# A change to a kernel

A Trainium2 kernel in raw Bass for eight cores. Each change is traced through the code before it is run; then its result is given, and at the end why.

## The inputs

From the reference program:

~~~python
D_MODEL = 1024
BATCH = 8
SEQ = 4096
DEPTH = 1
GRID_W = 64
CTX_LEN = 256
D_SSD = D_MODEL
SSD_HEADDIM = 64
SSD_HEADS = D_SSD // SSD_HEADDIM
SSD_GROUPS = 4
SSD_HEADS_PER_GROUP = SSD_HEADS // SSD_GROUPS
SSD_STATE = 128
CONV_W = 5
CHUNK = 128
CONV_DIM = D_SSD + 2 * SSD_GROUPS * SSD_STATE
D_FOURIER = D_MODEL // 2
FOURIER_GROUPS = 4
FOURIER_CH = D_FOURIER // FOURIER_GROUPS
D_MIX = D_SSD + D_FOURIER
D_PROJ = D_SSD + CONV_DIM + 2 * SSD_HEADS + D_FOURIER
N_EXPERT_GROUPS = 4
EXPERTS_PER_GROUP = 8
N_EXPERTS = N_EXPERT_GROUPS * EXPERTS_PER_GROUP
TOP_K_INNER = 2
D_EXPERT = D_MODEL // 2
EXPERT_BLOCK = 128
EPS = 1e-6
def setup_inputs(seed: int = 0) -> dict:
    key = jax.random.key(seed)
    ks = jax.random.split(key, 26)
    f32 = jnp.float32
    def nrm(k, shape, scale):
        return jax.random.normal(k, shape, f32) * scale
    def gain(k, shape):
        return 1.0 + 0.05 * jax.random.normal(k, shape, f32)
    dt0 = jnp.exp(jax.random.uniform(ks[10], (DEPTH, 2, SSD_HEADS), f32,
                                     math.log(1e-3), math.log(1e-1)))
    dt_bias = dt0 + jnp.log(-jnp.expm1(-dt0))
    a_log = jnp.log(jax.random.uniform(ks[11], (DEPTH, 2, SSD_HEADS), f32, 1.0, 16.0))
    return {
        'x': nrm(ks[0], (BATCH, SEQ, D_MODEL), 1.0),
        'c': nrm(ks[1], (BATCH, D_MODEL), 1.0),
        'ctx': nrm(ks[2], (BATCH, CTX_LEN, D_MODEL), 1.0),
        'c_ctx': nrm(ks[3], (D_MODEL,), 1.0),
        'w_mod': nrm(ks[4], (DEPTH, D_MODEL, 6 * D_MODEL), D_MODEL ** -0.5),
        'b_mod': nrm(ks[5], (DEPTH, 6 * D_MODEL), 0.02),
        'norm1': gain(ks[6], (DEPTH, D_MODEL)),
        'w_in': nrm(ks[7], (DEPTH, D_MODEL, D_PROJ), D_MODEL ** -0.5),
        'conv_w': nrm(ks[8], (DEPTH, CONV_W, CONV_DIM), CONV_W ** -0.5),
        'conv_b': nrm(ks[9], (DEPTH, CONV_DIM), 0.02),
        'dt_bias': dt_bias,
        'a_log': a_log,
        'd_skip': gain(ks[12], (DEPTH, SSD_HEADS)),
        'ssd_norm': gain(ks[13], (DEPTH, D_SSD)),
        'w_four': nrm(ks[14], (DEPTH, FOURIER_GROUPS, FOURIER_CH, FOURIER_CH), FOURIER_CH ** -0.5),
        'w_out': nrm(ks[15], (DEPTH, D_MIX, D_MODEL), D_MIX ** -0.5),
        'norm2': gain(ks[16], (DEPTH, D_MODEL)),
        'w_rg': nrm(ks[17], (DEPTH, D_MODEL, N_EXPERT_GROUPS), D_MODEL ** -0.5),
        'b_rg': nrm(ks[18], (DEPTH, N_EXPERT_GROUPS), 0.01),
        'w_re': nrm(ks[19], (DEPTH, N_EXPERT_GROUPS, D_MODEL, EXPERTS_PER_GROUP), D_MODEL ** -0.5),
        'b_re': nrm(ks[20], (DEPTH, N_EXPERT_GROUPS, EXPERTS_PER_GROUP), 0.01),
        'w_eg': nrm(ks[21], (DEPTH, N_EXPERTS, D_MODEL, D_EXPERT), D_MODEL ** -0.5),
        'w_eu': nrm(ks[22], (DEPTH, N_EXPERTS, D_MODEL, D_EXPERT), D_MODEL ** -0.5),
        'w_ed': nrm(ks[23], (DEPTH, N_EXPERTS, D_EXPERT, D_MODEL), D_EXPERT ** -0.5),
        'final_norm': gain(ks[24], (D_MODEL,)),
    }
~~~

## The kernel

This version passes the check below. Parts that the changes do not touch are left out, as marked.

~~~python
import contextlib
import numpy as np
import ml_dtypes
import concourse.bass as bass
import concourse.mybir as mybir
from concourse.bass_utils import run_bass_kernel_spmd
F32 = mybir.dt.float32
BF16 = mybir.dt.bfloat16
ALU = mybir.AluOpType
AF = mybir.ActivationFunctionType
AX = mybir.AxisListType
D = 1024
KC = 8
# ... lines 14 to 16 left out
NT = T // 128
# ... lines 18 to 20 left out
def _consts():
# ... lines 22 to 32 left out
    c["cs"] = np.concatenate([np.cos(ang), -np.sin(ang)], axis=1).astype(np.float32).astype(ml_dtypes.bfloat16)
    n = (128 * np.arange(32)[None, :] + k[:, None]).astype(np.int64)
    kk = (512 * np.arange(8)[:, None] + np.arange(512)[None, :]).astype(np.int64)
    m = (n[None, :, :, None] * kk[:, None, None, :]) % 4096
    a = (2.0 * np.pi / 4096.0) * m.astype(np.float64)
    tab = np.stack([np.cos(a), np.sin(a)], axis=3)
    c["dft_tab"] = np.ascontiguousarray(tab.astype(np.float32).astype(ml_dtypes.bfloat16))
    return c
_CONSTS = None
def _get_consts():
    global _CONSTS
# ... lines 44 to 51 stand in the diff
PP_N1, PP_BMOD, PP_N2, PP_SN = 0, 8, 56, 64
ORTHO = 1.0 / float(np.sqrt(4096.0 * 128.0))
def build():
    nc = bass.Bass("TRN2", target_bir_lowering=False)
    def din(name, shape, dt=F32):
        return nc.dram_tensor(name, list(shape), dt, kind="ExternalInput").ap()
    def dtmp(name, shape, dt):
        return nc.dram_tensor(name, list(shape), dt).ap()
    x_d = din("x", [T, D])
    ctx_d = din("ctx", [TC, D])
    cvec_d = din("cvec", [128, KC, 2])
    w_mod_d = din("w_mod", [D, 6 * D])
    pp_d = din("pp", [128, 128])
    ident_f_d = din("ident_f", [128, 128])
    ident_b_d = din("ident_b", [128, 128], BF16)
    w_in_d = din("w_in", [D, DPROJ])
    cpar_d = din("cpar", [128, 16, 6])
    rbig_d = din("rbig", [128, 6, D])
    rp_d = din("rp", [128, 128])
    masks_d = din("masks", [128, 5, 128])
    w_four_d = din("w_four", [4, 128, 128])
    w_out_d = din("w_out", [1536, D])
    wr_d = din("wr", [128, KC, 36])
    w_eg_d = din("w_eg", [32, 128, KC, 512])
    w_eu_d = din("w_eu", [32, 128, KC, 512])
# ... lines 77 to 83 stand in the diff
    four_s = dtmp("four_s", [4, 128, T], BF16)
    x1_s = dtmp("x1_s", [T, D], F32)
# ... lines 86 to 93 stand in the diff
    bt_s = dtmp("bt_s", [TA, 512], BF16)
    y_s = dtmp("y_s", [T, 1024], F32)
    yb_s = dtmp("yb_s", [T, 1024], F32)
    w_in_v = w_in_d.rearrange("(kc p) n -> p kc n", p=128)
    w_mod_v = w_mod_d.rearrange("(kc p) n -> p kc n", p=128)
    xs_v = xs_s.rearrange("(i p) c -> p i c", p=128)
# ... lines 100 to 107 stand in the diff
        return scope[0].enter_context(nc.sbuf_tensor("sb_" + name, list(shape), dt))
    def sem(name):
        return stk.enter_context(nc.semaphore(name))
    @contextlib.contextmanager
    def region():
        prev = scope[0]
        with contextlib.ExitStack() as inner:
            scope[0] = inner
            yield
        scope[0] = prev
    with stk, nc.Block() as block:
        banks = [stk.enter_context(nc.psum_tensor("ps_bank%d" % i, [128, 512], F32)) for i in range(8)]
        psm, pst, psA = banks[0], banks[1:3], banks[3:7]
        ident_f = sb("ident_f", [128, 128])
        ident_b = sb("ident_b", [128, 128], BF16)
# ... lines 123 to 137 left out
        with region():
# ... lines 139 to 168 left out
            with region():
# ... lines 170 to 173 left out
                cbm = [[sb("cbm%d_%d" % (c, i), [128, 128], BF16) for i in range(2)] for c in range(4)]
                Rb = [[sb("Rb%d_%d" % (c, i), [128, 512]) for i in range(2)] for c in range(4)]
                Eb = [sb("Eb%d" % c, [128, 512]) for c in range(4)]
                MTb = [[sb("MTb%d_%d" % (c, i), [128, 512], BF16) for i in range(2)] for c in range(4)]
                tmpb = [[sb("tmpb%d_%d" % (c, i), [128, 256]) for i in range(2)] for c in range(4)]
                yout = [[sb("yout%d_%d" % (c, i), [128, 256]) for i in range(2)] for c in range(4)]
                xdb = [[sb("xdb%d_%d" % (c, i), [128, 256], BF16) for i in range(2)] for c in range(4)]
                xddb = [[sb("xddb%d_%d" % (c, i), [128, 256], BF16) for i in range(2)] for c in range(4)]
                h32 = [sb("h32_%d" % c, [128, 256]) for c in range(4)]
                h16 = [sb("h16_%d" % c, [128, 256], BF16) for c in range(4)]
# ... lines 184 to 190 stand in the diff
            with region():
                wz = sb("wz", [128, KC, 1024], BF16)
                wout = sb("wout", [128, 12, 1024], BF16)
# ... lines 194 to 225 left out
            OH = [sb("OH%d" % j, [128, NT, 32]) for j in range(2)]
            Asum = sb("Asum", [128, NT * 32])
            rank = sb("rank", [128, NT, 32])
# ... lines 229 to 254 stand in the diff
            yb2 = [sb("yb2_%d" % i, [128, D]) for i in range(NF)]
            x1f = [sb("x1f%d" % i, [128, D]) for i in range(NF)]
            of = [sb("of%d" % i, [128, D]) for i in range(2)]
# ... lines 258 to 272 left out
        def mod_sp(sp):
            sp.dma_start(out=ident_f[:, :], in_=ident_f_d[:, :]).then_inc(d_const, 16)
            sp.dma_start(out=ident_b[:, :], in_=ident_b_d[:, :]).then_inc(d_const, 16)
# ... lines 276 to 283 left out
        def mod_act(act):
            act.wait_ge(d_const, 64)
            act.activation(out=svec[:, :, :], in_=cvec[:, :, :], func=AF.Silu).then_inc(s_silu, 1)
# ... lines 287 to 290 left out
        def mod_pe(pe):
            pe.wait_ge(s_silu, 1)
            for blk in range(12):
                b = wm[blk % 2]
                pe.wait_ge(d_wm[blk % 2], 16 * (blk // 2 + 1))
                if blk >= 4:
# ... lines 297 to 300 left out
                    for kc in range(KC):
                        mm = pe.matmul(banks[1 + blk % 2][:, :], lhsT=svb[:, kc, :], rhs=b[:, kc, :], start=(kc == 0), stop=(kc == KC - 1))
                    mm.then_inc(s_modg, 1)
                for j in range(4):
                    cj = blk * 4 + j
                    for kc in range(KC):
                        mm = pe.matmul(psm[:, cj * 2:cj * 2 + 2], lhsT=b[:, kc, j * 128:(j + 1) * 128], rhs=svec[:, kc, :],
                                       start=(kc == 0), stop=(kc == KC - 1))
                mm.then_inc(s_modc, 1)
        def mod_dve(dve):
# ... lines 311 to 320 left out
            dve.tensor_tensor(out=modT[:, :, :], in0=psm[:, 0:96].rearrange("p (c two) -> p c two", two=2),
                              in1=pp[:, PP_BMOD:PP_BMOD + 48].unsqueeze(2).to_broadcast([128, 48, 2]), op=ALU.add).then_inc(s_g12, 1)
# ... lines 323 to 327 left out
        d_zero = sem("d_zero")
# ... lines 329 to 357 left out
        def norm1_pe(pe):
            for i in range(NTA):
                ptb = pst[i % 2][:, :].bitcast(BF16)
# ... lines 361 to 363 left out
                for kc in range(KC):
                    mm = pe.transpose(ptb[:, kc * 128:(kc + 1) * 128], xn[i % 2][:, kc * 128:(kc + 1) * 128], ident_b[:, :])
                mm.then_inc(s_ut_tr, 1)
        def norm1_dve(dve):
            dve.wait_ge(s_rs, 1)
            dve.reciprocal(out=rs[:, :], in_=rs[:, :]).then_inc(s_rs, 1)
            for i in range(NTA):
                which = 1 if i < 2 else 0
                dve.wait_ge(s_ut_tr, i + 1)
                if i >= 2:
                    dve.wait_ge(s_uT, i - 1)
# ... lines 375 to 381 stand in the diff
                pool.wait_ge(s_utm, i + 1)
                pool.tensor_tensor(out=uT[:, :, i * 128:(i + 1) * 128], in0=utmp[i % 2][:, :, :],
                                   in1=modT[:, 0:8, which:which + 1].to_broadcast([128, KC, 128]), op=ALU.add).then_inc(s_uT, 1)
# ... lines 385 to 389 left out
        d_cast = [sem("d_cast%d" % i) for i in range(4)]
        s_pre0, s_cmm, s_cev, s_tap, s_silu2 = sem("s_pre0"), sem("s_cmm"), sem("s_cev"), sem("s_tap"), sem("s_silu2")
# ... lines 392 to 398 stand in the diff
            for n in range(first, min(last, 96)):
                if n >= 4:
                    pool.wait_ge(d_cast[n % 4], 16 * (n // 4))
                pool.dma_start(out=cast_list[n][0], in_=cast_list[n][1]).then_inc(d_cast[n % 4], 16)
# ... lines 403 to 406 left out
        def conv_sp(sp):
# ... lines 408 to 410 left out
            for cc in range(16):
# ... lines 412 to 414 left out
                if cc < 12:
                    sp.wait_ge(s_ctk, 5 * cc + 5)
                    dst = xs_v[:, :, cc * 128:(cc + 1) * 128] if cc < 8 else bt_v[:, :, (cc - 8) * 128:(cc - 7) * 128]
                    sp.dma_start(out=dst, in_=tokb[:, :, :]).then_inc(d_tokb, 16)
# ... lines 419 to 435 left out
        def conv_pe(pe):
            for cc in range(16):
# ... lines 438 to 440 left out
                for tb in range(9):
# ... lines 442 to 445 left out
                    for kc in range(KC):
                        mm = pe.matmul(psA[g % 4][:, 0:n], lhsT=wb[:, kc, j * 128:(j + 1) * 128], rhs=uT[:, kc, tok0:tok0 + n],
                                       start=(kc == 0), stop=(kc == KC - 1))
                    mm.then_inc(s_cmm, 1)
                if cc < 12:
                    pe.wait_ge(s_silu2, 2 * cc + 2)
                    for gi in range(5):
# ... lines 453 to 455 left out
                        ptb = pst[q % 2][:, :].bitcast(BF16)
                        for i in range(8 * gi, min(8 * gi + 8, NTA)):
                            mm = pe.transpose(ptb[:, (i % 8) * 128:(i % 8 + 1) * 128], post[cc % 2][:, i * 128:(i + 1) * 128], ident_b[:, :])
# ... lines 459 to 461 left out
            for c3 in range(3):
                for i in range(16 * c3, min(16 * c3 + 16, NTA)):
                    for kc in range(KC):
                        mm = pe.matmul(psA[c3][:, (i % 16) * 32:(i % 16 + 1) * 32], lhsT=uT[:, kc, i * 128:(i + 1) * 128], rhs=wdt[:, kc, :],
# ... lines 466 to 476 left out
        def conv_act(act):
            act.wait_ge(s_pre0, 2)
            for cc in range(16):
# ... lines 480 to 482 left out
                for tb in range(9):
                    n, _, off = tb_span(tb)
# ... lines 485 to 555 left out
        def fproj_pe(pe):
            pe.wait_ge(d_wf, 16)
            for k in range(32):
# ... lines 559 to 562 left out
                for kc in range(KC):
                    mm = pe.matmul(psA[k % 4][:, :], lhsT=wf[:, kc, g * 128:(g + 1) * 128], rhs=uT[:, kc, tok0:tok0 + 512],
# ... lines 565 to 925 left out
        def out_pe(pe):
            pe.wait_ge(d_e2, 32)
            pe.wait_ge(d_e, 32)
            for n in range(NE):
# ... lines 930 to 937 left out
                for nb in range(2):
                    for c in range(2):
# ... lines 940 to 943 left out
                        for kc in range(KC):
                            mm = pe.matmul(banks[4 * c + 1 + nb][:, :], lhsT=uTt[c][:, kc, :], rhs=wz[:, kc, nb * 512:(nb + 1) * 512],
                                           start=(kc == 0), stop=(kc == KC - 1))
                        mm.then_inc(s_om[c], 1)
                for c in range(2):
                    pe.wait_ge(s_oa[c], oa(n, A_YZ))
                    pe.wait_ge(s_ov[c], ov(n, V_U))
                    ptb = banks[4 * c][:, :].bitcast(BF16)
                    for kc in range(KC):
                        mm = pe.transpose(ptb[:, kc * 128:(kc + 1) * 128], yzb[c][:, kc * 128:(kc + 1) * 128], ident_b[:, :])
                    mm.then_inc(s_om[c], 1)
                for nb in range(2):
                    for c in range(2):
                        i = 2 * n + c
                        pe.wait_ge(s_ov[c], ov(n, V_CAT))
                        for k in range(12):
                            lh = catT[c][:, k, :] if k < 8 else four_sb[:, k - 8, i * 128:(i + 1) * 128]
                            mm = pe.matmul(banks[4 * c + 1 + nb][:, :], lhsT=lh, rhs=wout[:, k, nb * 512:(nb + 1) * 512], start=(k == 0), stop=(k == 11))
                        mm.then_inc(s_om[c], 1)
                for h2 in range(2):
                    for c in range(2):
                        pe.wait_ge(s_op[c], op_(n, P_H))
                        for k4 in range(4):
                            kc = 4 * h2 + k4
                            mm = pe.transpose(banks[4 * c + 1 + h2][:, k4 * 128:(k4 + 1) * 128], hn[c][:, kc * 128:(kc + 1) * 128], ident_f[:, :])
                        mm.then_inc(s_om[c], 1)
                for c in range(2):
                    pe.wait_ge(s_oa[c], oa(n, A_HT))
                    pe.wait_ge(s_ov[c], ov(n, V_HT))
                    for kc in range(KC):
                        mm = pe.matmul(banks[4 * c + 3][:, 0:36], lhsT=hT32[c][:, kc, :], rhs=wr[:, kc, :], start=(kc == 0), stop=(kc == KC - 1))
# ... lines 975 to 1058 left out
        s_rt = sem("s_rt")
# ... lines 1060 to 1069 left out
        def route_dve(dve):
# ... lines 1071 to 1073 left out
            dve.tensor_tensor(out=r_lg[:, :, :], in0=lgall[:, :, 0:4], in1=rp[:, 80:84].unsqueeze(1).to_broadcast([128, NT, 4]), op=ALU.add).then_inc(s_rt, 1)
            dve.wait_ge(s_rt, 1)
            dve.tensor_reduce(out=r_mx[:, :], in_=r_lg[:, :, :], axis=AX.X, op=ALU.max).then_inc(s_rt, 1)
            dve.wait_ge(s_rt, 2)
            dve.tensor_tensor(out=r_eg[:, :, :], in0=r_lg[:, :, :], in1=bc(r_mx[:, :], 4), op=ALU.subtract).then_inc(s_rt, 1)
            dve.tensor_tensor(out=r_oh[:, :, :], in0=r_lg[:, :, :], in1=bc(r_mx[:, :], 4), op=ALU.is_equal).then_inc(s_rt, 1)
            dve.wait_ge(s_rt, 5)
            dve.tensor_reduce(out=r_sg[:, :], in_=r_eg[:, :, :], axis=AX.X, op=ALU.add).then_inc(s_rt, 1)
            dve.wait_ge(s_rt, 6)
            dve.reciprocal(out=r_sg[:, :], in_=r_sg[:, :]).then_inc(s_rt, 1)
            dve.tensor_tensor(out=r_le[:, :, :, :], in0=lgall[:, :, 4:36].rearrange("p t (g x) -> p t g x", x=8),
                              in1=rp[:, 84:116].rearrange("p (g x) -> p g x", x=8).unsqueeze(1).to_broadcast([128, NT, 4, 8]), op=ALU.add).then_inc(s_rt, 1)
            dve.wait_ge(s_rt, 8)
            dve.tensor_tensor(out=r_le[:, :, :, :], in0=r_le[:, :, :, :], in1=r_oh[:, :, :].unsqueeze(3).to_broadcast([128, NT, 4, 8]), op=ALU.mult).then_inc(s_rt, 1)
            dve.wait_ge(s_rt, 9)
            dve.tensor_reduce(out=r_sel[:, :, :], in_=r_le[:, :, :, :].rearrange("p t g x -> p t x g"), axis=AX.X, op=ALU.add).then_inc(s_rt, 1)
            dve.wait_ge(s_rt, 10)
            dve.tensor_reduce(out=r_m1[:, :], in_=r_sel[:, :, :], axis=AX.X, op=ALU.max).then_inc(s_rt, 1)
            dve.wait_ge(s_rt, 11)
            dve.tensor_tensor(out=r_o1[:, :, :], in0=r_sel[:, :, :], in1=bc(r_m1[:, :], 8), op=ALU.is_equal).then_inc(s_rt, 1)
            dve.wait_ge(s_rt, 12)
            dve.scalar_tensor_tensor(out=r_s2[:, :, :], in0=r_o1[:, :, :], scalar=-1.0e30, in1=r_sel[:, :, :], op0=ALU.mult, op1=ALU.add).then_inc(s_rt, 1)
            dve.wait_ge(s_rt, 13)
            dve.tensor_reduce(out=r_m2[:, :], in_=r_s2[:, :, :], axis=AX.X, op=ALU.max).then_inc(s_rt, 1)
            dve.wait_ge(s_rt, 14)
            dve.tensor_tensor(out=r_o2[:, :, :], in0=r_s2[:, :, :], in1=bc(r_m2[:, :], 8), op=ALU.is_equal).then_inc(s_rt, 1)
            dve.tensor_tensor(out=r_e2[:, :], in0=r_m2[:, :], in1=r_m1[:, :], op=ALU.subtract).then_inc(s_rt, 1)
            dve.wait_ge(s_rt, 17)
            dve.tensor_scalar(out=gates[:, 0, :], in0=r_e2[:, :], scalar1=1.0, scalar2=None, op0=ALU.add).then_inc(s_rt, 1)
# ... lines 1103 to 1105 left out
            dve.tensor_tensor(out=gates[:, 0, :], in0=gates[:, 0, :], in1=r_sg[:, :], op=ALU.mult).then_inc(s_rt, 1)
            dve.wait_ge(s_rt, 20)
            dve.tensor_tensor(out=gates[:, 1, :], in0=gates[:, 0, :], in1=r_e2[:, :], op=ALU.mult).then_inc(s_rt, 1)
            for j, o in enumerate((r_o1, r_o2)):
                dve.tensor_tensor(out=gx(OH[j]), in0=o[:, :, :].unsqueeze(2).to_broadcast([128, NT, 4, 8]),
                                  in1=r_oh[:, :, :].unsqueeze(3).to_broadcast([128, NT, 4, 8]), op=ALU.mult).then_inc(s_rt, 1)
            dve.wait_ge(s_rt, 23)
            dve.tensor_tensor(out=Asum[:, :], in0=OH[0][:, :, :].rearrange("p t e -> p (t e)"), in1=OH[1][:, :, :].rearrange("p t e -> p (t e)"),
                              op=ALU.add).then_inc(s_rt, 1)
# ... lines 1115 to 1119 left out
            for ti in range(1, NT):
                dve.wait_ge(s_rt, 32 + ti)
                dve.tensor_tensor(out=PTb[:, ti, :], in0=PTb[:, ti - 1, :], in1=TTb[:, ti - 1, :], op=ALU.add).then_inc(s_rt, 1)
            dve.wait_ge(s_rt, 64)
# ... lines 1124 to 1131 stand in the diff
            for ex in range(1, 32):
                dve.wait_ge(s_rt, 68 + ex)
                dve.tensor_tensor(out=sblk[:, ex:ex + 1], in0=sblk[:, ex - 1:ex], in1=nblk[:, ex - 1:ex], op=ALU.add).then_inc(s_rt, 1)
            dve.wait_ge(s_rt, 100)
# ... lines 1136 to 1307 stand in the diff
        d_fnb, s_fv, s_fp, s_fa = sem("d_fnb"), sem("s_fv"), sem("s_fp"), sem("s_fa")
        def final_sp(sp):
            sp.dma_start(out=fnb[:, :], in_=rbig_d[:, 2, :]).then_inc(d_fnb, 16)
# ... lines 1311 to 1322 left out
        def final_pool(pool):
            def gather(m):
                for j, t in enumerate((ya, yb2)):
                    pool.indirect_dma_start(out=t[m % NF][:, :], out_offset=None, in_=y_sorted[:, :],
                                            in_offset=bass.IndirectOffsetOnAxis(ap=sloti[:, j, m:m + 1], axis=0)).then_inc(d_ya[m % NF], 16)
            for m in range(NF - 1):
                gather(m)
            for i in range(NT):
# ... lines 1331 to 1337 left out
                pool.tensor_tensor(out=o1[:, :], in0=o1[:, :], in1=g12[:, 1, :], op=ALU.mult).then_inc(s_fp, 1)
                pool.wait_ge(s_fp, 2 * i + 1)
                pool.wait_ge(d_x1f[i % NF], 16 * (i // NF + 1))
                pool.tensor_tensor(out=o1[:, :], in0=o1[:, :], in1=x1f[i % NF][:, :], op=ALU.add).then_inc(s_fp, 1)
        def final_act(act):
            for i in range(NT):
                par = i % 2
                act.wait_ge(s_fp, 2 * i + 2)
                if i >= 2:
                    act.wait_ge(d_out[par], 16 * (i // 2))
                    act.wait_ge(s_fv, 4 * (i - 2) + 4)
                act.activation(out=of2[par][:, :], in_=of[par][:, :], func=AF.Square, accum_out=ssf[:, 2 * par:2 * par + 1]).then_inc(s_fa, 1)
# ... lines 1350 to 1352 left out
        def final_dve(dve):
            dve.wait_ge(d_fnb, 16)
            for i in range(NT):
                q, par = i % NF, i % 2
# ... lines 1357 to 1479 left out
def _prep_inputs(inputs, b):
# ... lines 1481 to 1517 left out
    wr = np.concatenate([g("w_rg")[0], g("w_re")[0].transpose(1, 0, 2).reshape(D, 32)], axis=1)
    m["wr"] = np.ascontiguousarray(wr.reshape(KC, 128, 36).transpose(1, 0, 2))
# ... lines 1520 to 1529 stand in the diff
    m["dft_tab"] = c["dft_tab"]
    m["rp"] = rp
    m["masks"] = np.ascontiguousarray(np.stack([c["m_le"], c["m_gt"], c["m_ge"], c["m_lt"], c["ones"]], axis=1))
    m["ident_f"] = c["ident_f"]
    m["ident_b"] = c["ident_b"]
    return m
def kernel(**inputs):
# ... lines 1537 to 1539 left out
    return np.stack([r["out"] for r in res.results], axis=0)
~~~

## The check

Each version is built for the chip and then run in the instruction-level simulator with its race detector on. The run must end, and the outputs must be finite and agree with the reference within bounds. A version can fail by a data race, a semaphore race, a deadlock, NaN or inf, wrong values, a read of memory that it has not written, or a refusal by the build. The simulator fills memory that was never written with NaN and refuses most reads of bytes that still belong to an earlier tile.

## Change 1, to the kernel above

~~~diff
--- before.py
+++ after.py
@@ -44,8 +44,11 @@
     if _CONSTS is None:
         _CONSTS = _consts()
     return _CONSTS
-BS = 512
-NB = 48
+BS = 128
+NB = 96
+NSTR = 4
+NPS = NB // NSTR
+SKIP = 8192.0
 NDT = NTA * 32
 I32 = mybir.dt.int32
 RP_DTB, RP_ALOG, RP_DSKIP = 0, 32, 64
@@ -77,7 +80,7 @@
     w_ed_d = din("w_ed", [32, 128, 4, D])
     cs_d = din("cs", [128, 256], BF16)
     dft_d = din("dft_tab", [8, 128, 32, 2, 512], BF16)
-    hc_d = din("hc", [128, 128])
+    hc_d = din("hc", [128, 136])
     zeros_d = din("zeros", [2048, D], BF16)
     out_d = nc.dram_tensor("out", [T, D], F32, kind="ExternalOutput").ap()
     f_s = dtmp("f_s", [4, 128, T], BF16)
@@ -86,8 +89,7 @@
     h_s = dtmp("h_s", [T, D], BF16)
     hs_sorted = dtmp("hs_sorted", [NB * BS, D], BF16)
     y_sorted = dtmp("y_sorted", [NB * BS, D], F32)
-    wgs = dtmp("wgs", [32 * 128, 4096], BF16)
-    wus = dtmp("wus", [32 * 128, 4096], BF16)
+    wgu = dtmp("wgu", [32 * 128, 8192], BF16)
     wds = dtmp("wds", [32 * 128, 4096], BF16)
     bc_s = dtmp("bc_s", [8, 128, TA], BF16)
     xs_s = dtmp("xs_s", [TA, 1024], BF16)
@@ -100,8 +102,6 @@
     bt_v = bt_s.rearrange("(i p) c -> p i c", p=128)
     four_v = four_s.rearrange("g p t -> p g t")
     y_v = [y_s.rearrange("(i p) c -> p i c", p=128), yb_s.rearrange("(i p) c -> p i c", p=128)]
-    hs_v = hs_sorted.rearrange("(b s p) d -> b p s d", s=4, p=128)
-    ys_v = y_sorted.rearrange("(b s p) d -> b p s d", s=4, p=128)
     stk = contextlib.ExitStack()
     scope = [stk]
     def sb(name, shape, dt=F32):
@@ -184,7 +184,7 @@
         gates = sb("gates", [128, 2, NT])
         sloti = sb("sloti", [128, 2, NT], I32)
         widx = sb("widx", [128, NB], I32)
-        hc = sb("hc", [128, 128])
+        hc = sb("hc", [128, 136])
         masksE = sb("masksE", [128, 2, 128])
         with region():
             lgall = sb("lgall", [128, NT, 36])
@@ -229,26 +229,26 @@
             TTb = sb("TTb", [128, NT, 32])
             PTb = sb("PTb", [128, NT, 32])
             cnt = sb("cnt", [128, 32])
-            cmpj = sb("cmpj", [128, 32, 16])
+            cmpj = sb("cmpj", [128, 32, 32])
             nblk = sb("nblk", [128, 32])
             sblk = sb("sblk", [128, 32])
             eblk = sb("eblk", [128, 32])
             cmpb = sb("cmpb", [128, NB, 32])
             ebf = sb("ebf", [128, NB])
+            same = sb("same", [128, NB])
             tmpr = sb("tmpr", [128, NT, 32])
             slotf = sb("slotf", [128, 2, NT])
-        NH = 4
+        NH, NY = 4, 4
         with region():
             hsb = [sb("hsb%d" % i, [128, D], BF16) for i in range(NH)]
-        with region():
-            Wg = [[sb("Wg%d_%d" % (c, i), [128, KC * 512], BF16) for i in range(2)] for c in range(2)]
-            Wu = [[sb("Wu%d_%d" % (c, i), [128, KC * 512], BF16) for i in range(2)] for c in range(2)]
-            Wd = [[sb("Wd%d_%d" % (c, i), [128, 4 * D], BF16) for i in range(2)] for c in range(2)]
-            hsblk = [[sb("hsblk%d_%d" % (c, i), [128, 4, D], BF16) for i in range(2)] for c in range(2)]
-            hTblk = [sb("hTblk%d" % c, [128, KC, BS], BF16) for c in range(2)]
-            actT = [sb("actT%d" % c, [128, 4, BS], BF16) for c in range(2)]
-            sgb = [[sb("sgb%d_%d" % (c, i), [128, 512]) for i in range(2)] for c in range(2)]
-            yblk = [[sb("yblk%d_%d" % (c, i), [128, D]) for i in range(2)] for c in range(2)]
+            Wgu = [sb("Wgu%d" % s, [128, 2 * KC * 512], BF16) for s in range(NSTR)]
+            Wd = [sb("Wd%d" % s, [128, 4 * D], BF16) for s in range(NSTR)]
+            hsblk = [sb("hsblk%d" % i, [128, D], BF16) for i in range(NH)]
+            hTb = [sb("hTx%d" % i, [128, KC, 128], BF16) for i in range(2)]
+            sgb = [sb("sgb%d" % i, [128, 512]) for i in range(2)]
+            actb = [sb("actb%d" % i, [128, 512], BF16) for i in range(2)]
+            actT = [sb("actT%d" % i, [128, 4, 128], BF16) for i in range(2)]
+            yblk = [sb("yblk%d" % i, [128, D]) for i in range(NY)]
         NF = 3
         with region():
             ya = [sb("ya%d" % i, [128, D]) for i in range(NF)]
@@ -375,7 +375,7 @@
                 dve.tensor_tensor(out=utmp[i % 2][:, :, :], in0=pst[i % 2][:, :].bitcast(BF16).rearrange("p (k t) -> p k t", k=KC),
                                   in1=scA[:, :, which:which + 1].to_broadcast([128, KC, 128]), op=ALU.mult).then_inc(s_utm, 1)
         def norm1_pool(pool):
-            for b in range(12):
+            for b in range(NB * BS // 2048):
                 pool.dma_start(out=hs_sorted[b * 2048:(b + 1) * 2048, :], in_=zeros_d[:, :]).then_inc(d_zero, 16)
             for i in range(NTA):
                 which = 1 if i < 2 else 0
@@ -392,7 +392,7 @@
         s_ctr, s_ctk, s_dtm, s_dtv, s_dta = sem("s_ctr"), sem("s_ctk"), sem("s_dtm"), sem("s_dtv"), sem("s_dta")
         CL = TA + 4
         cast_list = []
-        for src, dst in ((w_eg_d, wgs), (w_eu_d, wus), (w_ed_d, wds)):
+        for src, dst in ((w_eg_d, wgu[:, 0:4096]), (w_eu_d, wgu[:, 4096:8192]), (w_ed_d, wds)):
             for ex in range(32):
                 cast_list.append((dst[ex * 128:(ex + 1) * 128, :], src.rearrange("e p k f -> e p (k f)")[ex]))
         def cast_weights(pool, first, last):
@@ -1124,8 +1124,8 @@
             dve.tensor_tensor(out=cnt[:, :], in0=PTb[:, NT - 1, :], in1=TTb[:, NT - 1, :], op=ALU.add).then_inc(s_rt, 1)
             dve.tensor_tensor(out=rank[:, :, :], in0=rank[:, :, :], in1=PTb[:, :, :], op=ALU.add).then_inc(s_rt, 1)
             dve.wait_ge(s_rt, 65)
-            dve.tensor_tensor(out=cmpj[:, :, :], in0=cnt[:, :].unsqueeze(2).to_broadcast([128, 32, 16]),
-                              in1=hc[:, 0:16].unsqueeze(1).to_broadcast([128, 32, 16]), op=ALU.is_gt).then_inc(s_rt, 1)
+            dve.tensor_tensor(out=cmpj[:, :, :], in0=cnt[:, :].unsqueeze(2).to_broadcast([128, 32, 32]),
+                              in1=hc[:, 0:32].unsqueeze(1).to_broadcast([128, 32, 32]), op=ALU.is_gt).then_inc(s_rt, 1)
             dve.wait_ge(s_rt, 67)
             dve.tensor_reduce(out=nblk[:, :], in_=cmpj[:, :, :], axis=AX.X, op=ALU.add).then_inc(s_rt, 1)
             dve.memset(sblk[:, 0:1], 0.0).then_inc(s_rt, 1)
@@ -1136,172 +1136,194 @@
             dve.tensor_tensor(out=eblk[:, :], in0=sblk[:, :], in1=nblk[:, :], op=ALU.add).then_inc(s_rt, 1)
             dve.wait_ge(s_rt, 101)
             dve.tensor_tensor(out=cmpb[:, :, :], in0=eblk[:, :].unsqueeze(1).to_broadcast([128, NB, 32]),
-                              in1=hc[:, 16:16 + NB].unsqueeze(2).to_broadcast([128, NB, 32]), op=ALU.is_le).then_inc(s_rt, 1)
+                              in1=hc[:, 32:32 + NB].unsqueeze(2).to_broadcast([128, NB, 32]), op=ALU.is_le).then_inc(s_rt, 1)
             dve.wait_ge(s_rt, 102)
             dve.tensor_reduce(out=ebf[:, :], in_=cmpb[:, :, :], axis=AX.X, op=ALU.add).then_inc(s_rt, 1)
             dve.wait_ge(s_rt, 103)
             dve.tensor_scalar(out=ebf[:, :], in0=ebf[:, :], scalar1=31.0, scalar2=128.0, op0=ALU.min, op1=ALU.mult).then_inc(s_rt, 1)
             dve.wait_ge(s_rt, 104)
-            dve.tensor_tensor(out=ebf[:, :], in0=ebf[:, :], in1=hc[:, 80:81].to_broadcast([128, NB]), op=ALU.add).then_inc(s_rt, 1)
+            dve.tensor_tensor(out=same[:, 1:NB], in0=ebf[:, 1:NB], in1=ebf[:, 0:NB - 1], op=ALU.is_equal).then_inc(s_rt, 1)
             dve.wait_ge(s_rt, 105)
+            dve.memset(same[:, 0:NB:NPS], 0.0).then_inc(s_rt, 1)
+            dve.tensor_tensor(out=ebf[:, :], in0=ebf[:, :], in1=hc[:, 128:129].to_broadcast([128, NB]), op=ALU.add).then_inc(s_rt, 1)
+            dve.wait_ge(s_rt, 107)
+            dve.scalar_tensor_tensor(out=ebf[:, :], in0=same[:, :], scalar=SKIP, in1=ebf[:, :], op0=ALU.mult, op1=ALU.add).then_inc(s_rt, 1)
+            dve.wait_ge(s_rt, 108)
             dve.tensor_copy(out=widx[:, :], in_=ebf[:, :]).then_inc(s_rt, 1)
             dve.tensor_scalar(out=sblk[:, :], in0=sblk[:, :], scalar1=float(BS), scalar2=None, op0=ALU.mult).then_inc(s_rt, 1)
-            dve.wait_ge(s_rt, 107)
+            dve.wait_ge(s_rt, 110)
             dve.tensor_tensor(out=rank[:, :, :], in0=rank[:, :, :], in1=sblk[:, :].unsqueeze(1).to_broadcast([128, NT, 32]), op=ALU.add).then_inc(s_rt, 1)
             for j in range(2):
-                dve.wait_ge(s_rt, 108 + 2 * j)
+                dve.wait_ge(s_rt, 111 + 2 * j)
                 dve.tensor_tensor(out=tmpr[:, :, :], in0=rank[:, :, :], in1=OH[j][:, :, :], op=ALU.mult).then_inc(s_rt, 1)
-                dve.wait_ge(s_rt, 109 + 2 * j)
+                dve.wait_ge(s_rt, 112 + 2 * j)
                 dve.tensor_reduce(out=slotf[:, j, :], in_=tmpr[:, :, :], axis=AX.X, op=ALU.add).then_inc(s_rt, 1)
-            dve.wait_ge(s_rt, 112)
+            dve.wait_ge(s_rt, 115)
             dve.tensor_copy(out=sloti[:, 0, :], in_=slotf[:, 0, :])
             dve.tensor_copy(out=sloti[:, 1, :], in_=slotf[:, 1, :])
         d_hs = [sem("d_hs%d" % i) for i in range(NH)]
         d_sc = [sem("d_sc%d" % i) for i in range(NH)]
+        d_wgu = [sem("d_wgu%d" % s) for s in range(NSTR)]
+        d_wd = [sem("d_wd%d" % s) for s in range(NSTR)]
+        blk_of = lambda t: (t % NSTR) * NPS + t // NSTR
+        last_w = nc.gpsimd.alloc_register("last_w")
+        def gather_w(pool, t, wt, src, done):
+            b = blk_of(t)
+            pool.indirect_dma_start(out=wt[t % NSTR][:, :], out_offset=None, in_=src[:, :],
+                                    in_offset=bass.IndirectOffsetOnAxis(ap=widx[:, b:b + 1], axis=0),
+                                    bounds_check=last_w, oob_is_err=False).then_inc(done[t % NSTR], 16)
         def sort_sp(sp):
             for i in range(NT):
                 if i >= NH:
                     sp.wait_ge(d_sc[i % NH], 32 * (i // NH))
                 sp.dma_start(out=hsb[i % NH][:, :], in_=h_s[i * 128:(i + 1) * 128, :]).then_inc(d_hs[i % NH], 16)
         def sort_pool(pool):
-            pool.wait_ge(d_zero, 192)
+            pool.reg_mov(last_w, 32 * 128 - 1)
+            pool.wait_ge(d_zero, 16 * (NB * BS // 2048))
             for i in range(NT):
                 pool.wait_ge(d_hs[i % NH], 16 * (i // NH + 1))
                 for j in range(2):
                     pool.indirect_dma_start(out=hs_sorted[:, :], out_offset=bass.IndirectOffsetOnAxis(ap=sloti[:, j, i:i + 1], axis=0),
                                             in_=hsb[i % NH][:, :], in_offset=None).then_inc(d_sc[i % NH], 16)
+            for i in range(4):
+                pool.wait_ge(d_cast[i], 16 * 24)
+            for t in range(NSTR):
+                gather_w(pool, t, Wgu, wgu, d_wgu)
+                gather_w(pool, t, Wd, wds, d_wd)
             for i in range(NH):
                 pool.wait_ge(d_sc[i], 32 * (NT // NH))
-        d_w = [[sem("d_w%d_%d" % (c, i)) for i in range(2)] for c in range(2)]
-        d_hb = [[sem("d_hb%d_%d" % (c, i)) for i in range(2)] for c in range(2)]
-        d_yb = [[sem("d_yb%d_%d" % (c, i)) for i in range(2)] for c in range(2)]
-        s_xm = [sem("s_xm%d" % c) for c in range(2)]
-        s_xa = [sem("s_xa%d" % c) for c in range(2)]
-        s_xv = [sem("s_xv%d" % c) for c in range(2)]
-        NX = NB // 2
-        xm_t = lambda n, j: 20 * n + j + 1
-        xm_g = lambda n, fc: 20 * n + 4 + 2 * fc + 1
-        xm_u = lambda n, fc: 20 * n + 4 + 2 * fc + 2
-        xm_d = lambda n, k: 20 * n + 12 + k + 1
-        xe_t = lambda n, j: 10 * n + j // 2 + 1
-        xe_f = lambda n, fc: 10 * n + 2 + fc + 1
-        xe_y = lambda n, s: 10 * n + 6 + s + 1
+        d_hb = [sem("d_hb%d" % i) for i in range(NH)]
+        d_yb = [sem("d_yb%d" % i) for i in range(NY)]
+        s_xhm, s_xg, s_xu, s_xam, s_xd = sem("s_xhm"), sem("s_xg"), sem("s_xu"), sem("s_xam"), sem("s_xd")
+        s_xha, s_xhv, s_xsg, s_xact, s_xat, s_xya, s_xyv = (sem("s_xha"), sem("s_xhv"), sem("s_xsg"), sem("s_xact"), sem("s_xat"),
+                                                            sem("s_xya"), sem("s_xyv"))
+        ph, pa, pg, pu, pd = banks[0], banks[1], banks[2:4], banks[4:6], banks[6:8]
+        phb, pab = ph[:, :].bitcast(BF16), pa[:, :].bitcast(BF16)
         def expert_pool(pool):
-            for i in range(4):
-                pool.wait_ge(d_cast[i], 16 * 24)
-            for n in range(NX):
-                for c in range(2):
-                    b, par = 2 * n + c, n % 2
-                    if n >= 2:
-                        pool.wait_ge(s_xm[c], xm_d(n - 2, 7))
-                    for wt, src in ((Wg, wgs), (Wu, wus), (Wd, wds)):
-                        pool.indirect_dma_start(out=wt[c][par][:, :], out_offset=None, in_=src[:, :],
-                                                in_offset=bass.IndirectOffsetOnAxis(ap=widx[:, b:b + 1], axis=0)).then_inc(d_w[c][par], 16)
+            for t in range(NSTR, NB):
+                pool.wait_ge(s_xu, t - NSTR + 1)
+                gather_w(pool, t, Wgu, wgu, d_wgu)
+                if t >= NSTR + 1:
+                    pool.wait_ge(s_xd, t - NSTR)
+                    gather_w(pool, t - 1, Wd, wds, d_wd)
+            pool.wait_ge(s_xd, NB - NSTR)
+            gather_w(pool, NB - 1, Wd, wds, d_wd)
+            for s in range(NSTR):
+                pool.wait_ge(d_wgu[s], 16 * NPS)
+                pool.wait_ge(d_wd[s], 16 * NPS)
         def expert_sp(sp):
-            for c in range(2):
-                sp.dma_start(out=hsblk[c][0][:, :, :], in_=hs_v[c]).then_inc(d_hb[c][0], 16)
-            for n in range(NX):
-                for c in range(2):
-                    if n + 1 < NX:
-                        if n >= 1:
-                            sp.wait_ge(s_xm[c], xm_t(n - 1, 3))
-                        sp.dma_start(out=hsblk[c][(n + 1) % 2][:, :, :], in_=hs_v[2 * (n + 1) + c]).then_inc(d_hb[c][(n + 1) % 2], 16)
-                for s_ in range(4):
-                    for c in range(2):
-                        sp.wait_ge(s_xa[c], xe_y(n, s_))
-                        sp.wait_ge(s_xv[c], xe_y(n, s_))
-                        sp.dma_start(out=ys_v[2 * n + c][:, s_, :], in_=yblk[c][s_ % 2][:, :]).then_inc(d_yb[c][s_ % 2], 16)
-            for c in range(2):
-                for i in range(2):
-                    sp.wait_ge(d_yb[c][i], 32 * NX)
+            def load(t):
+                if t >= NH:
+                    sp.wait_ge(s_xhm, t - NH + 1)
+                b = blk_of(t)
+                sp.dma_start(out=hsblk[t % NH][:, :], in_=hs_sorted[b * BS:(b + 1) * BS, :]).then_inc(d_hb[t % NH], 16)
+            for t in range(NH):
+                load(t)
+            for t in range(NB):
+                if t + NH < NB:
+                    load(t + NH)
+                b = blk_of(t)
+                sp.wait_ge(s_xya, t + 1)
+                sp.wait_ge(s_xyv, t + 1)
+                sp.dma_start(out=y_sorted[b * BS:(b + 1) * BS, :], in_=yblk[t % NY][:, :]).then_inc(d_yb[t % NY], 16)
+            for i in range(NY):
+                sp.wait_ge(d_yb[i], 16 * (NB // NY))
         def expert_pe(pe):
-            for n in range(NX):
-                par = n % 2
-                for j2 in range(4):
-                    for c in range(2):
-                        if j2 == 0:
-                            pe.wait_ge(d_hb[c][par], 16 * (n // 2 + 1))
-                        if n:
-                            if j2 % 2 == 0:
-                                pe.wait_ge(s_xa[c], xe_y(n - 1, 2 + j2 // 2))
-                            else:
-                                pe.wait_ge(s_xv[c], xe_y(n - 1, 2 + j2 // 2))
-                        ptb = banks[4 * c + j2][:, :].bitcast(BF16)
-                        for kk in range(2):
-                            kc = 2 * j2 + kk
-                            for s_ in range(4):
-                                mm = pe.transpose(ptb[:, kk * 512 + s_ * 128:kk * 512 + (s_ + 1) * 128],
-                                                  hsblk[c][par][:, s_, kc * 128:(kc + 1) * 128], ident_b[:, :])
-                        mm.then_inc(s_xm[c], 1)
+            def turn_rows(t):
+                pe.wait_ge(d_hb[t % NH], 16 * (t // NH + 1))
+                if t >= 1:
+                    pe.wait_ge(s_xha, t)
+                    pe.wait_ge(s_xhv, t)
+                for kc in range(KC):
+                    mm = pe.transpose(phb[:, kc * 128:(kc + 1) * 128], hsblk[t % NH][:, kc * 128:(kc + 1) * 128], ident_b[:, :])
+                mm.then_inc(s_xhm, 1)
+            def gate_up(t):
+                pe.wait_ge(d_wgu[t % NSTR], 16 * (t // NSTR + 1))
+                pe.wait_ge(s_xha, t + 1)
+                pe.wait_ge(s_xhv, t + 1)
+                if t >= 2:
+                    pe.wait_ge(s_xact, t - 1)
+                for dst, off, done in ((pg[t % 2], 0, s_xg), (pu[t % 2], KC * 512, s_xu)):
+                    for kc in range(KC):
+                        mm = pe.matmul(dst[:, :], lhsT=hTb[t % 2][:, kc, :], rhs=Wgu[t % NSTR][:, off + kc * 512:off + (kc + 1) * 512],
+                                       start=(kc == 0), stop=(kc == KC - 1))
+                    mm.then_inc(done, 1)
+            def turn_act(t):
+                pe.wait_ge(s_xact, t + 1)
+                if t >= 1:
+                    pe.wait_ge(s_xat, t)
                 for fc in range(4):
-                    for c in range(2):
-                        if fc == 0:
-                            pe.wait_ge(d_w[c][par], 48 * (n // 2 + 1))
-                            pe.wait_ge(s_xa[c], xe_t(n, 2))
-                            pe.wait_ge(s_xv[c], xe_t(n, 3))
-                        if fc >= 2:
-                            pe.wait_ge(s_xa[c], xe_f(n, fc - 2))
-                        for kc in range(KC):
-                            mm = pe.matmul(banks[4 * c + fc % 2][:, :], lhsT=Wg[c][par][:, kc * 512 + fc * 128:kc * 512 + (fc + 1) * 128],
-                                           rhs=hTblk[c][:, kc, :], start=(kc == 0), stop=(kc == KC - 1))
-                        mm.then_inc(s_xm[c], 1)
-                    for c in range(2):
-                        if fc >= 2:
-                            pe.wait_ge(s_xv[c], xe_f(n, fc - 2))
-                        for kc in range(KC):
-                            mm = pe.matmul(banks[4 * c + 2 + fc % 2][:, :], lhsT=Wu[c][par][:, kc * 512 + fc * 128:kc * 512 + (fc + 1) * 128],
-                                           rhs=hTblk[c][:, kc, :], start=(kc == 0), stop=(kc == KC - 1))
-                        mm.then_inc(s_xm[c], 1)
-                for s_ in range(4):
-                    for nb in range(2):
-                        for c in range(2):
-                            k = 2 * s_ + nb
-                            pe.wait_ge(s_xv[c], xe_f(n, 3))
-                            if k >= 4:
-                                pe.wait_ge(s_xa[c] if nb == 0 else s_xv[c], xe_y(n, s_ - 2))
-                            for fc in range(4):
-                                mm = pe.matmul(banks[4 * c + k % 4][:, :], lhsT=actT[c][:, fc, s_ * 128:(s_ + 1) * 128],
-                                               rhs=Wd[c][par][:, fc * D + nb * 512:fc * D + (nb + 1) * 512], start=(fc == 0), stop=(fc == 3))
-                            mm.then_inc(s_xm[c], 1)
+                    mm = pe.transpose(pab[:, fc * 128:(fc + 1) * 128], actb[t % 2][:, fc * 128:(fc + 1) * 128], ident_b[:, :])
+                mm.then_inc(s_xam, 1)
+            def down(t):
+                pe.wait_ge(d_wd[t % NSTR], 16 * (t // NSTR + 1))
+                pe.wait_ge(s_xat, t + 1)
+                if t >= 1:
+                    pe.wait_ge(s_xya, t)
+                    pe.wait_ge(s_xyv, t)
+                for nb in range(2):
+                    for fc in range(4):
+                        mm = pe.matmul(pd[nb][:, :], lhsT=actT[t % 2][:, fc, :], rhs=Wd[t % NSTR][:, fc * D + nb * 512:fc * D + (nb + 1) * 512],
+                                       start=(fc == 0), stop=(fc == 3))
+                mm.then_inc(s_xd, 1)
+            turn_rows(0)
+            for t in range(NB):
+                gate_up(t)
+                if t + 1 < NB:
+                    turn_rows(t + 1)
+                if t >= 1:
+                    down(t - 1)
+                turn_act(t)
+            down(NB - 1)
         def expert_act(act):
-            for n in range(NX):
-                for j2 in (0, 2):
-                    for c in range(2):
-                        act.wait_ge(s_xm[c], xm_t(n, j2))
-                        act.copy(out=hTblk[c][:, 2 * j2:2 * j2 + 2, :],
-                                 in_=banks[4 * c + j2][:, :].bitcast(BF16).rearrange("p (k t) -> p k t", k=2)).then_inc(s_xa[c], 1)
-                for fc in range(4):
-                    for c in range(2):
-                        act.wait_ge(s_xm[c], xm_g(n, fc))
-                        if fc >= 2:
-                            act.wait_ge(s_xv[c], xe_f(n, fc - 2))
-                        act.activation(out=sgb[c][fc % 2][:, :], in_=banks[4 * c + fc % 2][:, :], func=AF.Silu).then_inc(s_xa[c], 1)
-                for s_ in range(4):
-                    for c in range(2):
-                        act.wait_ge(s_xm[c], xm_d(n, 2 * s_))
-                        done = 2 * n + s_ // 2
-                        if done:
-                            act.wait_ge(d_yb[c][s_ % 2], 16 * done)
-                        act.copy(out=yblk[c][s_ % 2][:, 0:512], in_=banks[4 * c + (2 * s_) % 4][:, :]).then_inc(s_xa[c], 1)
+            def rows_a(t):
+                act.wait_ge(s_xhm, t + 1)
+                if t >= 2:
+                    act.wait_ge(s_xu, t - 1)
+                act.copy(out=hTb[t % 2][:, 0:4, :], in_=phb[:, 0:512].rearrange("p (k t) -> p k t", k=4)).then_inc(s_xha, 1)
+            def result_a(t):
+                act.wait_ge(s_xd, t + 1)
+                if t >= NY:
+                    act.wait_ge(d_yb[t % NY], 16 * (t // NY))
+                act.copy(out=yblk[t % NY][:, 0:512], in_=pd[0][:, :]).then_inc(s_xya, 1)
+            rows_a(0)
+            for t in range(NB):
+                act.wait_ge(s_xg, t + 1)
+                if t >= 2:
+                    act.wait_ge(s_xact, t - 1)
+                act.activation(out=sgb[t % 2][:, :], in_=pg[t % 2][:, :], func=AF.Silu).then_inc(s_xsg, 1)
+                if t + 1 < NB:
+                    rows_a(t + 1)
+                if t >= 1:
+                    result_a(t - 1)
+            result_a(NB - 1)
         def expert_dve(dve):
-            for n in range(NX):
-                for j2 in (1, 3):
-                    for c in range(2):
-                        dve.wait_ge(s_xm[c], xm_t(n, j2))
-                        dve.tensor_copy(out=hTblk[c][:, 2 * j2:2 * j2 + 2, :],
-                                        in_=banks[4 * c + j2][:, :].bitcast(BF16).rearrange("p (k t) -> p k t", k=2)).then_inc(s_xv[c], 1)
-                for fc in range(4):
-                    for c in range(2):
-                        dve.wait_ge(s_xm[c], xm_u(n, fc))
-                        dve.wait_ge(s_xa[c], xe_f(n, fc))
-                        dve.tensor_tensor(out=actT[c][:, fc, :], in0=banks[4 * c + 2 + fc % 2][:, :], in1=sgb[c][fc % 2][:, :], op=ALU.mult).then_inc(s_xv[c], 1)
-                for s_ in range(4):
-                    for c in range(2):
-                        dve.wait_ge(s_xm[c], xm_d(n, 2 * s_ + 1))
-                        done = 2 * n + s_ // 2
-                        if done:
-                            dve.wait_ge(d_yb[c][s_ % 2], 16 * done)
-                        dve.tensor_copy(out=yblk[c][s_ % 2][:, 512:1024], in_=banks[4 * c + (2 * s_ + 1) % 4][:, :]).then_inc(s_xv[c], 1)
+            def rows_v(t):
+                dve.wait_ge(s_xhm, t + 1)
+                if t >= 2:
+                    dve.wait_ge(s_xu, t - 1)
+                dve.tensor_copy(out=hTb[t % 2][:, 4:8, :], in_=phb[:, 512:1024].rearrange("p (k t) -> p k t", k=4)).then_inc(s_xhv, 1)
+            def result_v(t):
+                dve.wait_ge(s_xd, t + 1)
+                if t >= NY:
+                    dve.wait_ge(d_yb[t % NY], 16 * (t // NY))
+                dve.tensor_copy(out=yblk[t % NY][:, 512:1024], in_=pd[1][:, :]).then_inc(s_xyv, 1)
+            rows_v(0)
+            for t in range(NB):
+                dve.wait_ge(s_xu, t + 1)
+                dve.wait_ge(s_xsg, t + 1)
+                if t >= 2:
+                    dve.wait_ge(s_xam, t - 1)
+                dve.tensor_tensor(out=actb[t % 2][:, :], in0=pu[t % 2][:, :], in1=sgb[t % 2][:, :], op=ALU.mult).then_inc(s_xact, 1)
+                if t + 1 < NB:
+                    rows_v(t + 1)
+                if t >= 1:
+                    result_v(t - 1)
+                dve.wait_ge(s_xam, t + 1)
+                if t >= 2:
+                    dve.wait_ge(s_xd, t - 1)
+                dve.tensor_copy(out=actT[t % 2][:, :, :], in_=pab[:, 0:512].rearrange("p (k t) -> p k t", k=4)).then_inc(s_xat, 1)
+            result_v(NB - 1)
         d_ya = [sem("d_ya%d" % i) for i in range(NF)]
         d_x1f = [sem("d_x1f%d" % i) for i in range(NF)]
         d_out = [sem("d_out%d" % i) for i in range(2)]
@@ -1520,10 +1542,10 @@
     m["w_eg"] = np.ascontiguousarray(g("w_eg")[0].reshape(32, KC, 128, 512).transpose(0, 2, 1, 3))
     m["w_eu"] = np.ascontiguousarray(g("w_eu")[0].reshape(32, KC, 128, 512).transpose(0, 2, 1, 3))
     m["w_ed"] = np.ascontiguousarray(g("w_ed")[0].reshape(32, 4, 128, D).transpose(0, 2, 1, 3))
-    hc = np.zeros((128, 128), np.float32)
-    hc[:, 0:16] = (512.0 * np.arange(16))[None, :]
-    hc[:, 16:64] = np.arange(48, dtype=np.float32)[None, :]
-    hc[:, 80] = np.arange(128, dtype=np.float32)
+    hc = np.zeros((128, 136), np.float32)
+    hc[:, 0:32] = (128.0 * np.arange(32))[None, :]
+    hc[:, 32:128] = np.arange(96, dtype=np.float32)[None, :]
+    hc[:, 128] = np.arange(128, dtype=np.float32)
     m["hc"] = hc
     m["zeros"] = np.zeros((2048, D), dtype=ml_dtypes.bfloat16)
     m["cs"] = c["cs"]
~~~

### Trace

1. The hunks in order.
 - Constants: `BS` 512→128, `NB` 48→96, new `NSTR`=4, `NPS`=24, `SKIP`=8192.
 - `hc` widens to 136 columns. `wgs` and `wus` merge into `wgu` [4096, 8192]. `hs_v` and `ys_v` go.
 - SBUF: `cmpj` grows, `same` is new, and the sort and expert regions become one.
 - Zero-fill loop: 12 trips→6. Casts target column halves of `wgu`.
 - Routing: thresholds, the skip mask and `s_rt` counts.
 - Sort: first weight gathers, `last_w`, `d_wgu`, `d_wd`.
 - Expert phase rewritten: bank 0 `ph`, bank 1 `pa`, banks 2-3 `pg`, 4-5 `pu`, 6-7 `pd`, with twelve `s_x*` semaphores.
 - Host `hc` contents.

2. Are capacity and thresholds sufficient? There are 8192 assignments, so the blocks number at most 64 plus fewer than 32, within 96. One expert gets at most 4096 rows; `hc[:, 0:32]` holds 0..3968, giving up to 32 blocks. Columns 32:128 hold 0..95 and column 128 the partition number, as `hc[:, 32:32 + NB]` and `hc[:, 128:129]` expect. Sorted rows are 96·128 = 12288 = 6·2048; the wait is 16·6 = 96. These agree.

3. Do the `s_rt` counts hold? The clamp gives 104; `same` waits 104 and gives 105. The memset and the add of `hc` give 106 and 107, after the wait for 105, so the in-place `ebf` write follows the `same` read. `scalar_tensor_tensor` waits 107 and gives 108. The copy gives 109 and `sblk` 110. `rank` waits 110 and gives 111. The j loop gives 112, 113, 114, 115, and the last wait is 115. Every count matches.

4. Can a skipped gather leave wrong weights? `blk_of(t) = (t % 4)*24 + t//4`, so slot s walks blocks 24s..24s+23 in order. `same[:, 0:NB:NPS]` is zeroed at 0, 24, 48, 72, the blocks of t = 0..3, so each slot's first gather is real. A repeated expert gets an index of at least 8192 on all partitions, above `last_w` = 4095, and is dropped with `oob_is_err=False`; the slot still holds that expert from t-4. The largest real index is 31·128+127 = 4095. Values remain exact in fp32.

5. Space of the joined region, per partition: `hsb` 8 KiB, `Wgu` 64, `Wd` 32, `hsblk` 8, `hTb` 4, `sgb` 4, `actb` 2, `actT` 2, `yblk` 16, in all 140 KiB. The removed expert region took 176 KiB, so this fits. The early gathers land on addresses of the routing region. `sloti` is written without an increment, so the phase hand-over lies in left-out lines; `hsb` already reused that region through it. `widx` is in the outer scope.

6. Weight slots. For t = 4 the pool waits `s_xu` ≥ 1, after `gate_up(0)`. For t = 50 it waits 47, after `gate_up(46)`, the same slot 2. `Wd` for t-1 waits `s_xd` ≥ t-4, after `down(t-5)`; the last, 95, waits 92, after `down(91)`. Each slot semaphore has one gather outstanding, since its previous wait was passed by PE before the release. The final waits of 16·24 = 384 match 24 gathers per slot. The casts are waited for at 16·24 each before the first gather.

7. Is there a cycle among PE, ACT and DVE? For t = 0: `turn_rows(0)`, both row copies, `gate_up(0)`, Silu, multiply, `turn_rows(1)`, `turn_act(0)`, then the `actT` copy. For t = 1: `gate_up(1)` needs `s_xha`, `s_xhv` ≥ 2, given by `rows_a(1)` and `rows_v(1)`, whose `s_xhm` = 2 comes from trip 0. `down(0)` needs `s_xat` ≥ 1, given at the end of DVE's trip 0. At t = 50, `turn_act` waits `s_xact` 51 and `s_xat` 50; DVE gives 51 before needing `s_xam` 51. At the end `down(95)`, `result_a(95)` and `result_v(95)` follow. SP loads t+4 after `s_xhm` ≥ t+1 and stores t after both halves. No cycle appears.

8. Buffer reuse. `hTb[t % 2]` waits `s_xu` ≥ t-1, after `gate_up(t-2)`. `sgb` and `pg`/`pu` wait `s_xact` ≥ t-1. `actb` waits `s_xam` ≥ t-1, `actT` waits `s_xd` ≥ t-1. `yblk` at t = 4 waits 16 on slot 0, the store of t = 0. The byte ranges are ordered.

9. PSUM by bank, not by byte. `pg` is read by ACT and `pu` by DVE, in different banks; `pd[0]` goes to ACT and `pd[1]` to DVE, different banks; `pa` is read by DVE alone. Bank 0 differs. ACT runs `act.copy(out=hTb[t % 2][:, 0:4, :], in_=phb[:, 0:512]...)` and DVE runs `dve.tensor_copy(out=hTb[t % 2][:, 4:8, :], in_=phb[:, 512:1024]...)`. `phb` is `ph` as BF16: 1024 elements, 2 KiB, one bank. The halves are disjoint bytes of the same bank on all four quadrants.

10. Does any wait order these two reads? Both wait for `s_xhm` ≥ t+1, and from t = 2 for `s_xu` ≥ t-1. Neither waits for the other's `s_xha` or `s_xhv`. At t = 0 both are the first instruction of their engine, released by the same increment of `turn_rows(0)`. They start together on bank 0. The Trainium skill's page on PSUM says that ScalarE and VectorE touching one bank and quadrant at once raise `PSUM_COLLISION`, reads against reads and disjoint columns included. The removed code split by bank: ACT took `j2` 0 and 2, DVE 1 and 3, each `banks[4 * c + j2]`. So the bank separation was lost here, and the pair recurs for all 96 blocks.

11. Operand legality. The matmuls write [128, 512] fp32, one bank. Transposes write BF16 into BF16 views in aligned pairs. VectorE's multiply has one PSUM input. The gathers come from the pool queue. `last_w` is set by `reg_mov` before any gather; how the builder takes a register there is not printed. Ten more semaphores are allocated, and the total cannot be formed.

12. Weighing. Routing, skip logic, slot reuse and progress close. The remaining fault is the unordered ACT and DVE reads of bank 0, met at the first expert block on any schedule where both engines are free. The doubt is whether the detector counts two reads of one bank as a conflict. The forecast is a PSUM bank conflict in `rows_a` against `rows_v`.

Verdict before the run: it fails with a data race (chance of passing: 40 in 100).

### Result

The version failed with a data race.

~~~text
PsumBankConflict: PSUM bank conflict (core 0): DVE READ(ps_bank0) and the earlier Activation READ(ps_bank0) both use PSUM bank 0, partitions 0-31, and nothing orders them: the earlier instruction is Activation instruction #2243 and engine DVE is only synchronized with Activation instructions through #2242.
Prior Instruction I-22568 : ACT TensorCopy out=[dt.bfloat16@sb_hTx0_set:[[1024, 128], [1, 512]]] in=[dt.bfloat16@ps_bank0_set:[[1024, 128], [1, 512]]]  update:S[s_xha]++1
Current Instruction I-29965 : DVE TensorCopy out=[dt.bfloat16@sb_hTx0_set+512:[[1024, 128], [1, 512]]] in=[dt.bfloat16@ps_bank0_set+512:[[1024, 128], [1, 512]]]  update:S[s_xhv]++1
~~~

## Trying a fix

Steps 9 and 10 found this fault: DVE's read in `rows_v`, I-29965, meets ACT's read in `rows_a`, I-22568, on `ps_bank0`, with DVE ordered only through Activation #2242. A DVE wait on `s_xha` supplies the missing order; every bank is already assigned.

~~~diff
--- before.py
+++ after.py
@@ -1301,4 +1301,5 @@
             def rows_v(t):
                 dve.wait_ge(s_xhm, t + 1)
+                dve.wait_ge(s_xha, t + 1)
                 if t >= 2:
                     dve.wait_ge(s_xu, t - 1)
~~~

DVE now reads bank 0 after ACT's copy of the same block, and `turn_rows(t + 1)` still waits for both, so ACT's next read follows too. No cycle arises: `rows_a(t + 1)` needs `s_xhm`, `s_xu` and Silu of block t, whose `s_xact` wait is for block t-2. No memory or semaphore is added. The remaining risk is a fault hidden behind the first block, such as the skipped gathers; the other printed banks and counts close. Chance of passing: 85 in 100.

The patched version passed the check.

The run confirms that one DVE wait on `s_xha` clears the report and exposes no further fault. It does not test a chip, as the patched version was not run on one. The patch cures the fault: the two bank 0 reads of a block can no longer overlap, and that overlap is what it gives up. A wait of `rows_a` on `s_xhv` is another place to mend; no run tested it.

## Why change 1 failed

The rule that decides the case is on the Trainium skill's PSUM page: two engines on one bank and quadrant collide even when both only read and their columns are disjoint. The detector applies the same rule. Before the change the bank index `4 * c + j2` kept ACT on even `j2` and DVE on odd, so their row copies needed no mutual wait. On a chip, overlapping reads would raise the error and mostly return wrong data.

The trace in hindsight. The forecast was right. Steps 9 and 10 decided it. Step 10 overstates: "both are the first instruction of their engine" is false, as the message numbers the copy Activation #2243; `rows_a(0)` and `rows_v(0)` are first only within the expert functions. "They start together" is likewise not shown; missing order suffices. Recounted and sound: the 140 against 176 KiB, `s_rt` up to 115, ten more semaphores, 96 recurrences. Step 5 leaned on left-out lines for the phase hand-over. The result settles step 12's doubt, since the detector does report two reads. The failing run alone cannot confirm the steps that found no fault; the patched version passed with the lines of steps 2 to 6 unchanged.

To carry over. When a rewrite packs data that two engines formerly drained from separate PSUM banks into one bank, check that a wait orders ScalarE's and VectorE's accesses per bank and quadrant, reads and disjoint columns included.
